# A change to a kernel

A Trainium2 kernel in raw Bass. Each change is traced through the code before it is run; then its result is given, and at the end why.

## The inputs

From the reference program:

~~~python
D_MODEL = 1024
BATCH = 1
SEQ = 512
DEPTH = 1
GRID_W = 64
CTX_LEN = 256
RET_HEADS = 4
RET_DK = D_MODEL // RET_HEADS
RET_DV = 2 * D_MODEL // RET_HEADS
RET_CHUNK = 128
DIFF_DH = 64
DIFF_HEADS = D_MODEL // (2 * DIFF_DH)
DIFF_DV = 2 * DIFF_DH
Q_BLOCK = 128
N_EXPERTS = 32
TOP_K = 4
D_FF = D_MODEL
SWIGLU_LIMIT = 7.0
SWIGLU_ALPHA = 1.702
MOE_BLOCK = 128
ROPE_BASE = 10000.0
EPS = 1e-6
RET_QK_W = RET_HEADS * RET_DK
RET_V_W = RET_HEADS * RET_DV
DIFF_QK_W = DIFF_HEADS * 2 * DIFF_DH
DIFF_V_W = DIFF_HEADS * DIFF_DV
IN_SPLITS = (RET_QK_W, RET_QK_W, RET_V_W, RET_V_W, DIFF_QK_W, DIFF_QK_W, DIFF_V_W, D_MODEL, D_MODEL)
IN_COLS = sum(IN_SPLITS)
kernel_name = "hybrid_retention_diffattn_moe_dit_block"
_drawn_inputs = setup_inputs
def setup_inputs(seed: int = 0) -> dict:
    key = jax.random.key(seed)
    ks = jax.random.split(key, 32)
    f32 = jnp.float32
    nrm = lambda k, shape, s: jax.random.normal(k, shape, f32) * s
    decay_base = jnp.asarray(np.log(2.0 ** (5 + np.arange(RET_HEADS)) - 1.0), f32)
    return {
        "x": nrm(ks[0], (BATCH, SEQ, D_MODEL), 1.0),
        "c": nrm(ks[1], (BATCH, D_MODEL), 1.0),
        "ctx": nrm(ks[2], (BATCH, CTX_LEN, D_MODEL), 1.0),
        "c_ctx": nrm(ks[3], (D_MODEL,), 1.0),
        "norm1_g": 1.0 + nrm(ks[4], (DEPTH, D_MODEL), 0.1),
        "norm2_g": 1.0 + nrm(ks[5], (DEPTH, D_MODEL), 0.1),
        "w_mod": nrm(ks[6], (DEPTH, D_MODEL, 6 * D_MODEL), 0.5 * D_MODEL ** -0.5),
        "b_mod": nrm(ks[7], (DEPTH, 6 * D_MODEL), 0.02),
        "w_in": nrm(ks[8], (DEPTH, D_MODEL, IN_COLS), D_MODEL ** -0.5),
        "ret_decay_logit": decay_base[None, None, :] + nrm(ks[9], (DEPTH, 2, RET_HEADS), 0.1),
        "ret_norm_g": 1.0 + nrm(ks[10], (DEPTH, RET_HEADS, RET_DV), 0.1),
        "diff_q_norm_g": 1.0 + nrm(ks[11], (DEPTH, DIFF_DH), 0.1),
        "diff_k_norm_g": 1.0 + nrm(ks[12], (DEPTH, DIFF_DH), 0.1),
        "diff_lambda": nrm(ks[13], (DEPTH, 4, DIFF_DH), 0.1),
        "diff_norm_g": 1.0 + nrm(ks[14], (DEPTH, DIFF_DV), 0.1),
        "w_br_ret": nrm(ks[15], (DEPTH, RET_V_W, D_MODEL), RET_V_W ** -0.5),
        "w_br_diff": nrm(ks[16], (DEPTH, DIFF_V_W, D_MODEL), DIFF_V_W ** -0.5),
        "w_out": nrm(ks[17], (DEPTH, D_MODEL, D_MODEL), D_MODEL ** -0.5),
        "router_w": nrm(ks[18], (DEPTH, D_MODEL, N_EXPERTS), D_MODEL ** -0.5),
        "router_b": nrm(ks[19], (DEPTH, N_EXPERTS), 0.01),
        "exp_w1": nrm(ks[20], (DEPTH, N_EXPERTS, D_MODEL, 2 * D_FF), D_MODEL ** -0.5),
        "exp_b1": nrm(ks[21], (DEPTH, N_EXPERTS, 2 * D_FF), 0.02),
        "exp_w2": nrm(ks[22], (DEPTH, N_EXPERTS, D_FF, D_MODEL), D_FF ** -0.5),
        "exp_b2": nrm(ks[23], (DEPTH, N_EXPERTS, D_MODEL), 0.02),
    }
def setup_inputs(seed=0):
    import zlib
    import numpy as np
    out = dict(_drawn_inputs(seed))
    spreads = {}
    factors = {'ret_norm_g': 3.147,
     'diff_q_norm_g': 5.822,
     'diff_k_norm_g': 6.012,
     'diff_lambda': 8.0,
     'diff_norm_g': 2.776,
     'router_b': 4.099,
     'exp_b1': 8.0,
     'exp_b2': 8.0}
    for name, (base, spread) in spreads.items():
        noise = np.random.default_rng([zlib.crc32(name.encode()), seed]).standard_normal(out[name].shape)
        drawn = base * np.exp(spread * noise) if base else spread * noise
        out[name] = __import__('jax').numpy.asarray(drawn.astype(out[name].dtype))
    for name, factor in factors.items():
        out[name] = (out[name] * factor).astype(out[name].dtype)
    return out
~~~

## The kernel

This version passes the check below. Parts that the changes do not touch are left out, as marked.

~~~python
from contextlib import ExitStack
import concourse.bass as bass
from concourse import mybir
F32 = mybir.dt.float32
F32R = mybir.dt.float32r
BF16 = mybir.dt.bfloat16
I32 = mybir.dt.int32
U32 = mybir.dt.uint32
ALU = mybir.AluOpType
ACT = mybir.ActivationFunctionType
AX = mybir.AxisListType
P = 128
D = 1024
KC = D // P
L = 512
LT = L // P
C = 256
CT = C // P
T = L + C
TT = T // P
COL = 512
KH = 4
NRAW = 4
NSPL = 2
ERAW = 6
ESPL = 4
RET_HEADS = 4
DK = D // RET_HEADS
# ... lines 29 to 31 left out
DH = 64
HG = 4
GROUPS = 2
N_EXPERTS = 32
TOP_K = 4
# ... lines 37 to 45 left out
RET0, RET_N = 24, 8
GA0 = RET0 + RET_N * RET_HEADS
DIFF0, DIFF_N = GA0 + 4, 8
GB0 = DIFF0 + DIFF_N * GROUPS
OUT0 = GB0 + 4
MOE0, MOE_N = OUT0 + 4, 12
C_ID = 0
C_TRI = C_ID + P
# ... lines 54 to 63 left out
N_CONST = C_EYE3 + N_EXPERTS
A_WORDS = 17920
# ... lines 66 to 68 left out
A_ACC = A_WORDS - 4096
A_PROB = 0
A_AT = 3072
A_OY, A_DV, A_DQT, A_DKT = 4608, 5632, 8704, 10752
A_ACC2 = 0
A_XN = 4096
A_GFB, A_GAB, A_A2B, A_SH2B = 8192, 9216, 10240, 11264
# ... lines 76 to 83 stand in the diff
A_XG, A_Y, A_GS, A_LS, A_TH, A_AC = 0, 1024, 2048, 2560, 3072, 9216
MOD_A = 2 * D // COL
# ... lines 86 to 88 left out
def at(i, per, k):
    return i * per + k
class Steps:
    def __init__(self, eng, sem, base=0):
        self.eng, self.sem, self.base, self.k = eng, sem, base, 0
    def did(self, ins):
        ins.then_inc(self.sem, 1)
        self.k += 1
    def wait(self):
        self.eng.wait_ge(self.sem, self.base + self.k)
def build(nc, a, scratch):
    mod_d, h2_d, list_d, acc_d, accr_d = scratch
    ctx = ExitStack()
    with ctx:
        def sb(name, shape, dt=F32):
            return ctx.enter_context(nc.sbuf_tensor(name, shape, dt))
        def sem(name):
            return ctx.enter_context(nc.semaphore(name))
        cst = sb("cst", [P, N_CONST])
# ... lines 108 to 110 left out
        hhi = sb("hhi", [P, KC, T], F32R)
        hlo = sb("hlo", [P, KC, T], F32R)
        yhi = sb("yhi", [P, KH, L], F32R)
        ylo = sb("ylo", [P, KH, L], F32R)
        ar = sb("ar", [P, A_WORDS])
        cc = sb("cc", [P, KC, 2])
# ... lines 117 to 122 left out
        half = sb("half", [P, 16])
        hsc = sb("hsc", [P, RET_HEADS, 8])
        hs = sb("hs", [P, 8])
        gqk = sb("gqk", [P, 2, DH])
        dng = sb("dng", [P, 1])
        lam = sb("lam", [P, 8])
        nmx = sb("nmx", [P, 2, 2])
        den = sb("den", [P, 2, 2])
# ... lines 131 to 135 left out
        def F(off, *shape):
            n = 1
            for s in shape:
                n *= s
            v = ar[:, off:off + n]
            if len(shape) == 1:
                return v
            names = "abc"[:len(shape)]
            return v.rearrange("p (%s) -> p %s" % (" ".join(names), " ".join(names)),
                               **{names[k]: shape[k] for k in range(len(shape) - 1)})
        ps = ctx.enter_context(nc.psum_tensor("ps", [P, 8, 512], F32))
        psf = ps[:, :, :].rearrange("p b n -> p (b n)")
        ident = cst[:, C_ID:C_ID + P]
        s_const = sem("s_const")
        s_cvec = sem("s_cvec")
# ... lines 151 to 156 left out
        s_init = sem("s_init")
        hi_made = sem("hi_made")
        lo_made = sem("lo_made")
        w_used = sem("w_used")
# ... lines 161 to 166 left out
        pool_pre = sem("pool_pre")
# ... lines 168 to 201 left out
        gg_out = sem("gg_out")
        accr_stored = sem("accr_stored")
        accr_back = sem("accr_back")
# ... lines 205 to 215 left out
        mx_done = sem("mx_done")
        p_done = sem("p_done")
# ... lines 218 to 229 left out
        bd_out = sem("bd_out")
        m_sum = sem("m_sum")
        m_hi = sem("m_hi")
        m_lo = sem("m_lo")
        vec2 = sem("vec2")
        x_again = sem("x_again")
        xn_done = sem("xn_done")
# ... lines 237 to 239 left out
        pool_t = sem("pool_t")
# ... lines 241 to 243 left out
        h2_out = sem("h2_out")
# ... lines 245 to 250 stand in the diff
        cnt_done = sem("cnt_done")
# ... lines 252 to 255 left out
        items_ready = sem("items_ready")
# ... lines 257 to 263 stand in the diff
        gathered = sem("gathered")
# ... lines 265 to 283 left out
        hh = [h[:, :, :].rearrange("p a b -> p (a b)").rearrange("p (s k n) -> p s k n", s=3, k=KH) for h in (hhi, hlo)]
# ... lines 285 to 290 stand in the diff
        nxt = sb("nxt", [P, 2], I32)
        lamt = F(A_GAP, 4, DH)
        linit = F(A_GAP + 4 * DH, N_EXPERTS, 2).bitcast(I32)
# ... lines 294 to 306 left out
        topv = R(LT, 8)
        topf = R(LT, 8)
        gate = R(LT, TOP_K)
        gsum = R(LT, 2)
        logit = R(LT, N_EXPERTS)
        onehot = R(LT * TOP_K, N_EXPERTS)
        mask3 = R(LT, 3 * N_EXPERTS)
        slot = R(LT * TOP_K)
        junk32 = R(N_EXPERTS)
        lrow = R(LT * TOP_K).bitcast(I32)
        lval = R(LT * TOP_K, 2).bitcast(I32)
# ... lines 318 to 324 stand in the diff
                hi(base, per, 0, 2 * cg + 3)
                used(base, per, 0, 2 * cg + 1)
                for f in range(4):
                    c = 4 * cg + f
                    if c >= 2:
# ... lines 330 to 356 stand in the diff
            for j in range(1, 4):
                lo(base, per, 0, j)
                if j == 3:
                    lo(base, per, 0, 4)
                if j % 2 == 1:
                    for f in range(4):
                        c = 2 * (j - 1) + f
                        dve.wait_ge(gg_tanh, done + c + 1)
                        if base == GA0:
                            if c == 0:
                                dve.wait_ge(br_out, KC * RET_HEADS)
                        elif c == 0:
                            dve.wait_ge(bd_out, KC * GROUPS)
# ... lines 370 to 375 stand in the diff
                m = base - RET0 + j - NRAW + 1
                if base == MOD0:
                    if j >= NRAW:
                        sp.wait_ge(mod_used, j - NRAW + 1)
                elif isinstance(i, int) and per * i + base - RET0 + j < NRAW:
                    sp.wait_ge(mod_used, MOD_N - NRAW + j + 1)
# ... lines 382 to 424 left out
            with sp.Fori(0, GROUPS) as g:
                diff_group(g, range(DIFF_N))
            for j in range(4):
                load(rows(w_in, (j % 2) * KH * P, GB + (j // 2) * COL), GB0, 0, 0, j)
            for j in range(4):
                load(rows(a["w_out"], (j % 2) * KH * P, (j // 2) * COL), OUT0, 0, 0, j)
            sp.wait_ge(bd_out, 16)
            sp.wait_ge(accr_stored, 16)
            sp.dma_start(F(A_ACC2, 4096), accr_d).then_inc(accr_back, 16)
            sp.wait_ge(gg_out, 16)
            for t in range(LT):
                sp.dma_start(F(A_XN, LT, D)[:, t, :], a["x"][t * P:(t + 1) * P, :]).then_inc(x_again, 16)
            sp.wait_ge(mod_stored, 32)
            for off, src in ((A_GFB, mod_d[0:1, 5 * D:6 * D]), (A_GAB, mod_d[0:1, 2 * D:3 * D]),
# ... lines 439 to 444 stand in the diff
            W1COL = (0, 2, 1, 3)
            def moe_block(e, i, j):
                jj = j % MOE_N
                one = slice(e, e + 1) if isinstance(e, int) else bass.ds(e, 1)
                if jj < 8:
                    src = a["exp_w1"][one, (jj % 2) * KH * P:(jj % 2 + 1) * KH * P,
                                      W1COL[jj // 2] * COL:(W1COL[jj // 2] + 1) * COL]
# ... lines 452 to 464 stand in the diff
            for j in range(NRAW):
                moe_block(0, 0, j)
            for t in range(LT):
                sp.wait_ge(n2_done, t + 1)
                sp.dma_start(h2_d[t * P:(t + 1) * P, :], F(A_HT, 2, D)[:, t % 2, :]).then_inc(h2_stored[t % 2], 16)
# ... lines 470 to 478 stand in the diff
                for j in range(ESPL, MOE_N):
# ... lines 480 to 493 left out
            for t in range(LT):
                sp.dma_start(F(A_XG if t == 0 else A_Y if t == 1 else A_GS if t == 2 else A_HT, D),
                             acc_d[t * P:(t + 1) * P, :]).then_inc(acc_back, 16)
# ... lines 497 to 499 left out
            sp.wait_ge(stored, 16 * LT)
# ... lines 501 to 510 stand in the diff
                           allow_slow_non_contiguous=True).then_inc(s_small, 16)
            pool.dma_start(lgx[:, :], a["ret_decay_logit"].rearrange("o n -> o n").broadcast_to((P, 8))).then_inc(s_small, 16)
            for h in range(RET_HEADS):
                pool.dma_start(hsc[:, h, 4:8], a["ret_norm_g"][h, :].rearrange("(c p) -> p c", p=P),
                           allow_slow_non_contiguous=True).then_inc(s_small, 16)
            pool.dma_start(gqk[:, 0, :], a["diff_q_norm_g"].broadcast_to((P, DH))).then_inc(s_small, 16)
            pool.dma_start(gqk[:, 1, :], a["diff_k_norm_g"].broadcast_to((P, DH))).then_inc(s_small, 16)
            pool.dma_start(dng[:, :], a["diff_norm_g"].rearrange("o p -> p o"),
                           allow_slow_non_contiguous=True).then_inc(s_small, 16)
# ... lines 520 to 527 left out
            st.did(pool.iota(linit[:, :, 0:1], [[0, N_EXPERTS]], base=L, channel_multiplier=1))
            st.wait()
# ... lines 530 to 535 stand in the diff
                hold()
                st.did(pool.tensor_scalar(sm[:, m0:m0 + n], src, 1.0 / mean, EPS, ALU.mult, ALU.add))
# ... lines 538 to 547 left out
            with pool.Fori(0, GROUPS) as g:
                for t in range(LT + TT):
                    pool.wait_ge(q_sum, at(g, LT + TT, t + 1))
                    rstd(ss[:, 0:8], 8, DH, Steps(pool, pool_d, at(g, LT + TT + LT, t))).then_inc(q_rstd, 1)
                for t in range(LT):
                    pool.wait_ge(ob_sum, at(g, LT, t + 1))
# ... lines 554 to 575 stand in the diff
            pool.wait_ge(items_ready, 1)
            pool.wait_ge(list_back, 16)
            n_items = pool.value_load(count_i[0:1, 0:1], min_val=N_EXPERTS, max_val=MAX_BLOCKS)
            def gather():
                pool.indirect_dma_start(F(A_XG, D), None, h2_d,
                                        bass.IndirectOffsetOnAxis(ap=nxt[:, 0:1], axis=0)).then_inc(gathered, 16)
# ... lines 582 to 617 left out
        def _(act):
            def hi(base, per, i, j):
                s = j % NRAW
                if not (isinstance(i, int) and per * i + base + j - RET0 < NSPL):
# ... lines 622 to 627 stand in the diff
            act.activation(lgt[:, 1, :], lgt[:, 0, :], ACT.Exp).then_inc(r_exp, 1)
            act.activation(lam[:, 2:4], lam[:, 0:2], ACT.Exp).then_inc(r_exp, 1)
            for t in range(TT):
# ... lines 631 to 633 left out
                act.activation(F(A_SQ, D), F(A_X, TT, D)[:, t, :], ACT.Square,
                               accum_out=ss[:, t:t + 1]).then_inc(x_sq, 1)
# ... lines 636 to 654 left out
            with act.Fori(0, RET_HEADS) as h:
# ... lines 656 to 679 left out
                for t in range(LT):
                    act.activation(F(A_GATE, LT, DV)[:, t, :], ps[:, 3 + t, :], ACT.Tanh,
                                   scale=0.5).then_inc(g_tanh, 1)
                for t in range(LT):
# ... lines 684 to 686 left out
                    act.activation(F(A_TMP, L), ps[:, (5 + t) % 8, :], ACT.Square,
                                   accum_out=ss[:, t:t + 1]).then_inc(o_sq, 1)
                for c in range(4):
                    act.wait_ge(yt_done, at(h, LT, LT))
                    act.activation(yhi[:, c, :], ps[:, 1 + c, :], ACT.Identity,
                                   scale=hs[:, 4 + c:5 + c]).then_inc(yt_hi, 1)
# ... lines 693 to 699 stand in the diff
                B = (DIFF0, DIFF_N, g)
                hi(*B, 2)
                hi(*B, 3)
                rawt = F(A_PROB, TT, 512)
                def tile_out(n, bank):
                    act.activation(rawt[:, n % TT, :], ps[:, bank, :], ACT.Copy).then_inc(q_raw, 1)
# ... lines 706 to 723 left out
                for t in range(TT):
                    act.activation(F(A_DV, TT, 512)[:, t, :], ps[:, (4 + t) % 8, :],
                                   ACT.Copy).then_inc(dv_out, 1)
                for t in range(TT):
                    act.wait_ge(q_turned, at(g, LT + TT, LT + t + 1))
                    act.activation(F(A_DKT, HG, T)[:, :, t * P:(t + 1) * P],
# ... lines 730 to 742 stand in the diff
                                   ACT.Copy).then_inc(at_out, 1)
                def out_squares(qt):
                    act.wait_ge(ov_done, at(g, NU, HG * qt + HG))
                    for c in range(HG):
                        ins = act.activation(F(A_OY, 2, 512)[:, 0, c * P:(c + 1) * P], ps[:, 6 + qt % 2, c * P:(c + 1) * P],
                                             ACT.Square, scale=rd[:, qt % 2, c, 0:1], accum_out=ss[:, 8 + c:9 + c])
                    ins.then_inc(ob_sum, 1)
                def y_high(qt):
                    act.wait_ge(yd_turned, at(g, LT, qt + 1))
# ... lines 752 to 762 stand in the diff
                        y_high(u // HG - 1)
                out_squares(LT - 1)
# ... lines 765 to 774 stand in the diff
                act.wait_ge(xn_done, LT + t + 1)
                if t:
                    act.wait_ge(n2_sq, t)
# ... lines 778 to 792 stand in the diff
                else:
                    act.wait_ge(e_used, at(i, MOE_N, j - ESPL + 1))
                act.wait_ge(e_loaded[j % ERAW], at(i, 16 * MOE_N // ERAW, 16 * (j // ERAW + 1)))
                act.activation(e_whi[j % ESPL], e_raw[j % ERAW], ACT.Copy).then_inc(e_hi, 1)
# ... lines 797 to 837 left out
        def _(dve):
# ... lines 839 to 885 left out
            lb = lgt[:, 0, RET_HEADS:8].unsqueeze(2)
            st.did(V.tensor_scalar(hsc[:, :, 0:1], lf, 1.0, None, ALU.mult))
            st.did(V.tensor_scalar(hsc[:, :, 1:2], lb, -1.0, None, ALU.mult))
# ... lines 889 to 894 stand in the diff
            st.did(V.tensor_scalar(lam[:, 5:6], lam[:, 4:5], -LAMBDA_INIT, None, ALU.add))
# ... lines 896 to 914 left out
            for k in range(KC):
# ... lines 916 to 918 left out
                for s, (n0, n1) in enumerate(((0, L), (L, T))):
# ... lines 920 to 922 left out
                    st.did(V.tensor_scalar(tm[:, s, 0:n1 - n0], ps[:, 2 * (k % 3) + s, 0:n1 - n0],
                                           mcols[:, 2 * s + 1, k:k + 1], mcols[:, 2 * s, k:k + 1], ALU.mult, ALU.add))
                    st.wait()
                    V.tensor_tensor(hlo[:, k, n0:n1], tm[:, s, 0:n1 - n0], hhi[:, k, n0:n1].bitcast(F32),
# ... lines 927 to 933 stand in the diff
            dve.wait_ge(mod_stored, 32)
            RS = 7
            with dve.Fori(0, RET_HEADS) as h:
# ... lines 937 to 1001 left out
                for f in range(KC):
# ... lines 1003 to 1005 left out
                    V.tensor_tensor(acc[:, f, :], acc[:, f, :], ps[:, f, :], ALU.add).then_inc(br_out, 1)
# ... lines 1007 to 1009 left out
            with dve.Fori(0, GROUPS) as g:
# ... lines 1011 to 1017 stand in the diff
                lo(*B, 3)
                rawt = F(A_PROB, TT, 512)
# ... lines 1020 to 1059 left out
                lo(*B, 7)
# ... lines 1061 to 1070 stand in the diff
                    dve.wait_ge(p_done, at(g, 2 * NU, 2 * u + 2))
                    sd.did(V.reciprocal(r, den[:, u % 2, :]))
                    sd.wait()
# ... lines 1074 to 1078 left out
                def out_tile(qt):
# ... lines 1080 to 1086 left out
                    V.tensor_tensor(heads(F(A_OY, 2, 512)[:, 1, :]), heads(ps[:, 6 + qt % 2, :]),
                                    yscale[:, :].unsqueeze(2).broadcast_to((P, HG, 2 * DH)), ALU.mult).then_inc(yd_done, 1)
                def y_low(qt):
                    dve.wait_ge(yd_hi, at(g, LT, qt + 1))
                    cols = lambda v: v[:, :, qt * P:(qt + 1) * P]
# ... lines 1092 to 1101 stand in the diff
                    if u % HG == 0 and u > HG:
# ... lines 1103 to 1107 left out
                for f in range(KC):
                    if f == 4:
                        lo(*B, 8)
# ... lines 1111 to 1129 stand in the diff
            tl.did(V.scalar_tensor_tensor(out=F(A_A2B, D), in0=F(A_A2B, D), scalar=1.0, in1=F(A_HT, D),
                                          op0=ALU.add, op1=ALU.mult))
# ... lines 1132 to 1138 stand in the diff
                                    ALU.add).then_inc(xn_done, 1)
            for t in range(LT):
# ... lines 1141 to 1146 left out
                                              op0=ALU.mult, op1=ALU.mult))
# ... lines 1148 to 1154 stand in the diff
                tl.did(V.max(topv[:, t, :], logit[:, t, :]))
# ... lines 1156 to 1168 left out
                tl.did(V.tensor_tensor(mask3[:, t, 0:32], mask3[:, t, 0:32], mask3[:, t, 32:64], ALU.add))
# ... lines 1170 to 1200 stand in the diff
            dve.wait_ge(opos_done, 1)
# ... lines 1202 to 1207 left out
            for q in range(2):
                tl.did(V.tensor_copy(items_i[0:1, q * ITEMS:q * ITEMS + N_EXPERTS], iota[0:1, :]))
                tl.did(V.tensor_copy(items_i[0:1, q * ITEMS + N_EXPERTS:(q + 1) * ITEMS],
# ... lines 1211 to 1218 stand in the diff
            actlo = ylo[:, 2:4, :].rearrange("p a (k n) -> p (a k) n", n=P)
# ... lines 1220 to 1282 left out
            for t in range(LT):
                s = F(A_XG if t == 0 else A_Y if t == 1 else A_GS if t == 2 else A_HT, D)
                V.tensor_tensor(xn[:, t, :], xn[:, t, :], s, ALU.add).then_inc(res_ready, 1)
        @block.tensor
        def _(pe):
            def mm(out, lhsT, rhs, start, stop, skip=False):
# ... lines 1289 to 1299 stand in the diff
                            if kk == 0 and ready:
# ... lines 1301 to 1307 stand in the diff
                    last.then_inc(w_used, 1)
            def branch(base, per, i, done, ready):
# ... lines 1310 to 1429 left out
            with pe.Fori(0, GROUPS) as g:
                B = (DIFF0, DIFF_N, g)
                NQ, NU = LT + TT, LT * HG
# ... lines 1433 to 1495 left out
                for u in range(NU):
# ... lines 1497 to 1503 left out
                    if u + 2 < NU:
                        pe.wait_ge(at_out, at(g, NU, u + 1))
# ... lines 1506 to 1508 left out
                pe.wait_ge(yd_lo, at(g, LT, LT))
# ... lines 1510 to 1519 stand in the diff
                    pe.wait_ge(xn_done, 8)
# ... lines 1521 to 1529 left out
                if t >= 2:
                    pe.wait_ge(m_ready, t - 1)
                for k in range(KC):
# ... lines 1533 to 1546 stand in the diff
            pe.wait_ge(flag_ready, 1)
            mm(ps[0:96, 0, 0:1], tri[0:96, 0:96], small[0:96, 0:1], True, True).then_inc(opos_done, 1)
# ... lines 1549 to 1557 left out
            bias = F(A_BIAS, 1536).bitcast(BF16)
# ... lines 1559 to 1565 left out
            pe.wait_ge(items_ready, 1)
# ... lines 1567 to 1573 stand in the diff
                        for kh in range(2):
                            j = 2 * gidx + kh
                            pe.wait_ge(e_lo, at(i, MOE_N, j + 1))
                            for kq in range(KH):
                                kk = KH * kh + kq
# ... lines 1579 to 1680 left out
        nc.dram_tensor("h2_d", (L + P, D), F32, kind="Internal").ap(),
        nc.dram_tensor("list_d", (L * N_EXPERTS, 2), I32, kind="Internal").ap(),
        nc.dram_tensor("acc_d", (L + P, D), F32, kind="Internal").ap(),
        nc.dram_tensor("accr_d", (P, 4096), F32, kind="Internal").ap(),
# ... lines 1685 to 1688 left out
~~~

## The check

Each version is built for the chip and then run in the instruction-level simulator with its race detector on. The run must end, and the outputs must be finite and agree with the reference within bounds. A version can fail by a data race, a semaphore race, a deadlock, NaN or inf, wrong values, a read of memory that it has not written, or a refusal by the build. The simulator fills memory that was never written with NaN and refuses most reads of bytes that still belong to an earlier tile.

## Change 1, to the kernel above

~~~diff
--- before.py
+++ after.py
@@ -76,8 +76,8 @@
 A_H2T = 0
 A_HT = 12288
 A_BIAS = 14336
-A_BSRC, A_BR = 10240, 1024
-A_TX = 13824
+A_BSRC, A_BR = 1024, 0
+A_TX = 13312
 A_GAP = 13312
 A_RT = 15872
 A_EW = 10240
@@ -245,6 +245,7 @@
         lg_done = sem("lg_done")
         m_ready = sem("m_ready")
         pos_done = sem("pos_done")
+        ones_made = sem("ones_made")
         g_exp = sem("g_exp")
         g_arg = sem("g_arg")
         route_ready = sem("route_ready")
@@ -257,7 +258,6 @@
         listed = sem("listed")
         list_back = sem("list_back")
         b_loaded = sem("b_loaded")
-        b_ready = sem("b_ready")
         pool_m = sem("pool_m")
         pool_tick = sem("pool_tick")
         acc_zeroed = sem("acc_zeroed")
@@ -285,6 +285,8 @@
         e_raw = [raw[:, k, :, :] for k in range(NRAW)] + [F(A_EW + k * KH * COL, KH, COL) for k in range(2)]
         e_whi = [whi[:, 0, :, :], whi[:, 1, :, :], hh[0][:, 0], hh[0][:, 1]]
         e_wlo = [wlo[:, 0, :, :], wlo[:, 1, :, :], hh[1][:, 0], hh[1][:, 1]]
+        mhi = [yhi[:, c, :] if c < KH else hhi[:, c, 0:L] for c in range(KC)]
+        mlo = [ylo[:, c, :] if c < KH else hlo[:, c, 0:L] for c in range(KC)]
         items_i = sb("items_i", [1, 2 * ITEMS], I32)
         count_i = sb("count_i", [1, 2], I32)
         cur = sb("cur", [P, 2], I32)
@@ -318,7 +320,7 @@
         listsb = R(4 * N_EXPERTS, 2).bitcast(I32)
         allone = R(P)
         block = ctx.enter_context(nc.Block())
-        def act_gate(act, hi, used, base, done):
+        def act_gate(act, hi, used, base, done, after=None):
             per = 0
             for cg in range(2):
                 hi(base, per, 0, 2 * cg + 2)
@@ -330,27 +332,28 @@
                         act.wait_ge(gg_out, done + c - 1)
                     act.activation(F(A_TMP if base == GA0 else A_OY, 2, 512)[:, c % 2, :], ps[:, c, :],
                                    ACT.Tanh, scale=0.5).then_inc(gg_tanh, 1)
-        def bias_thirds(dve, tl, bias):
+                    if after and f:
+                        after(c - 1)
+                if after:
+                    after(4 * cg + 3)
+        def bias_thirds(dve, tl, bias, c):
             V = nc.vector
             r1 = F(A_BR, D)
-            dve.wait_ge(b_loaded, 32)
-            for c in range(3):
-                cols = slice(c * 1024, (c + 1) * 1024)
-                src = F(A_BSRC, 3 * D)[0:32, cols]
-                tl.did(V.tensor_copy(bias[0:32, cols], src))
-                tl.wait()
-                tl.did(V.tensor_tensor(r1[0:32, :], src, bias[0:32, cols], ALU.subtract))
-                tl.wait()
-                tl.did(V.tensor_copy(bias[32:64, cols], r1[0:32, :]))
-                tl.wait()
-                tl.did(V.tensor_copy(src, bias[32:64, cols]))
-                tl.wait()
-                ins = V.tensor_tensor(bias[64:96, cols], r1[0:32, :], src, ALU.subtract)
-                if c < 2:
-                    tl.did(ins)
-                else:
-                    ins.then_inc(b_ready, 1)
-        def dve_gate(dve, lo, base, done):
+            if c == 0:
+                dve.wait_ge(b_loaded, 32)
+            cols = slice(c * 1024, (c + 1) * 1024)
+            src = F(A_BSRC, 3 * D)[0:32, cols]
+            tl.did(V.tensor_copy(bias[0:32, cols], src))
+            tl.wait()
+            tl.did(V.tensor_tensor(r1[0:32, :], src, bias[0:32, cols], ALU.subtract))
+            tl.wait()
+            tl.did(V.tensor_copy(bias[32:64, cols], r1[0:32, :]))
+            tl.wait()
+            tl.did(V.tensor_copy(src, bias[32:64, cols]))
+            tl.wait()
+            tl.did(V.tensor_tensor(bias[64:96, cols], r1[0:32, :], src, ALU.subtract))
+            tl.wait()
+        def dve_gate(dve, lo, base, done, summed=None, low=None):
             V = nc.vector
             acc = F(A_ACC, KC, L)
             per = 0
@@ -370,6 +373,12 @@
                         V.scalar_tensor_tensor(out=acc[:, c, :],
                                                in0=F(A_TMP if base == GA0 else A_OY, 2, 512)[:, c % 2, :], scalar=1.0,
                                                in1=acc[:, c, :], op0=ALU.add, op1=ALU.mult).then_inc(gg_out, 1)
+                        if summed:
+                            summed(c)
+                            if f:
+                                low(c - 1)
+                    if low:
+                        low(2 * (j - 1) + 3)
         @block.sync
         def _(sp):
             def load(src, base, per, i, j, cols=COL):
@@ -439,6 +448,10 @@
                              (A_A2B, mod_d[0:1, 4 * D:5 * D]), (A_SH2B, mod_d[0:1, 3 * D:4 * D]),
                              (A_HT, a["norm2_g"])):
                 sp.dma_start(F(off, D), src.broadcast_to((P, D))).then_inc(vec2, 16)
+            sp.wait_ge(m_sum, KC)
+            bsrc = F(A_BSRC, 3 * D)
+            sp.dma_start(bsrc[0:N_EXPERTS, 0:2 * D], a["exp_b1"]).then_inc(b_loaded, 16)
+            sp.dma_start(bsrc[0:N_EXPERTS, 2 * D:3 * D], a["exp_b2"]).then_inc(b_loaded, 16)
             sp.wait_ge(m_lo, KC)
             sp.dma_start(rw[:, :, :], a["router_w"].rearrange("(k p) n -> p k n", p=P)).then_inc(vec2, 16)
             sp.dma_start(rb[:, :], a["router_b"].broadcast_to((P, N_EXPERTS))).then_inc(vec2, 16)
@@ -452,13 +465,10 @@
                 else:
                     src = a["exp_w2"][one, (jj - 8) // 2 * KH * P:((jj - 8) // 2 + 1) * KH * P,
                                       (jj % 2) * COL:(jj % 2 + 1) * COL]
-                if isinstance(i, int) and j < ERAW:
-                    if j < NRAW:
-                        sp.wait_ge(hi_made, OUT0 - RET0 + j + 1)
-                        sp.wait_ge(lo_made, OUT0 - RET0 + j + 1)
-                    else:
-                        sp.wait_ge(b_ready, 1)
-                else:
+                if isinstance(i, int) and j < NRAW:
+                    sp.wait_ge(hi_made, OUT0 - RET0 + j + 1)
+                    sp.wait_ge(lo_made, OUT0 - RET0 + j + 1)
+                elif not isinstance(i, int) or j >= ERAW:
                     sp.wait_ge(e_lo, at(i, MOE_N, j - ERAW + 1))
                 sp.dma_start(e_raw[j % ERAW], src.rearrange("o (k p) n -> p (o k) n", p=P)).then_inc(
                     e_loaded[j % ERAW], 16)
@@ -470,9 +480,6 @@
             for k in range(2):
                 sp.wait_ge(h2_stored[k], 16 * LT // 2)
             sp.wait_ge(h2_turned, 2 * LT)
-            bsrc = F(A_BSRC, 3 * D)
-            sp.dma_start(bsrc[0:N_EXPERTS, 0:2 * D], a["exp_b1"]).then_inc(b_loaded, 16)
-            sp.dma_start(bsrc[0:N_EXPERTS, 2 * D:3 * D], a["exp_b2"]).then_inc(b_loaded, 16)
             for j in range(NRAW, MOE_N + ESPL):
                 moe_block(j // MOE_N, 0, j)
             with sp.Fori(1, N_EXPERTS - 1) as i:
@@ -501,10 +508,6 @@
         @block.gpsimd
         def _(pool):
             st = Steps(pool, pool_pre)
-            pool.dma_start(cc[:, :, 0:1], a["c"].rearrange("o (k p) -> p k o", p=P),
-                           allow_slow_non_contiguous=True).then_inc(s_cvec, 16)
-            pool.dma_start(cc[:, :, 1:2], a["c_ctx"].rearrange("(o k p) -> p k o", p=P, o=1),
-                           allow_slow_non_contiguous=True).then_inc(s_cvec, 16)
             pool.dma_start(cst[:, :], a["consts"]).then_inc(s_const, 16)
             pool.dma_start(F(A_BMOD, 6 * D)[0:2, :], a["b_mod"].broadcast_to((2, 6 * D))).then_inc(s_bmod, 16)
             pool.dma_start(mcols[:, 4, :], a["norm1_g"].rearrange("o (k p) -> p (o k)", p=P),
@@ -530,6 +533,11 @@
             for b in range(4):
                 pool.dma_start(list_d[b * P * N_EXPERTS:(b + 1) * P * N_EXPERTS, :].rearrange(
                     "(p e) w -> p (e w)", e=N_EXPERTS), linit[:, :, :].rearrange("p e w -> p (e w)")).then_inc(s_init, 16)
+            st.did(pool.memset(F(A_ACC, 4096), 0.0))
+            st.wait()
+            pool.dma_start(h2_d[L:L + P, :], F(A_ACC, D)).then_inc(s_init, 16)
+            for t in range(LT + 1):
+                pool.dma_start(acc_d[t * P:(t + 1) * P, :], F(A_ACC, D)).then_inc(s_init, 16)
             def hold():
                 pool.sem_inc(pool_tick, 1)
             def rstd(src, n, mean, st, out=None, m0=0):
@@ -554,22 +562,15 @@
                     rstd(ss[:, 8:12], HG, 2 * DH, Steps(pool, pool_d, at(g, LT + TT + LT, LT + TT + t)),
                          out=rs[:, 8:12]).then_inc(ob_rstd, 1)
             pool.wait_ge(m_lo, KC)
-            pool.memset(allone, 1.0)
+            pool.memset(allone, 1.0).then_inc(ones_made, 1)
             for t in range(LT):
                 pool.wait_ge(n2_sq, t + 1)
                 rstd(ss[:, t:t + 1], 1, D, Steps(pool, pool_t, t), out=rs[:, t:t + 1], m0=t).then_inc(n2_rstd, 1)
-            pool.wait_ge(cnt_done, 1)
-            stt = Steps(pool, pool_t, LT)
-            stt.did(pool.memset(F(A_XG, D), 0.0))
-            stt.wait()
-            pool.dma_start(h2_d[L:L + P, :], F(A_XG, D)).then_inc(s_init, 16)
-            for t in range(LT + 1):
-                pool.dma_start(acc_d[t * P:(t + 1) * P, :], F(A_XG, D)).then_inc(s_init, 16)
-            pool.wait_ge(route_ready, 1)
-            pool.wait_ge(s_init, 16 * (4 + 2 + LT))
-            for n in range(LT * TOP_K):
-                pool.indirect_dma_start(list_d, bass.IndirectOffsetOnAxis(ap=lrow[:, n:n + 1], axis=0),
-                                        lval[:, n, :], None).then_inc(listed, 16)
+            for t in range(LT):
+                pool.wait_ge(route_ready, t + 1)
+                for n in range(t * TOP_K, (t + 1) * TOP_K):
+                    pool.indirect_dma_start(list_d, bass.IndirectOffsetOnAxis(ap=lrow[:, n:n + 1], axis=0),
+                                            lval[:, n, :], None).then_inc(listed, 16)
             pool.wait_ge(listed, 16 * LT * TOP_K)
             pool.dma_start(listsb[:, :, :].rearrange("p (b e) w -> p b (e w)", b=4),
                            list_d.rearrange("(b p e) w -> p b (e w)", p=P, e=N_EXPERTS)).then_inc(list_back, 16)
@@ -622,6 +623,10 @@
                     act.wait_ge(w_used, at(i, per, base - RET0 + j - NSPL + 1))
                 act.wait_ge(raw_loaded[s], at(i, 16 * per // NRAW, 16 * (base // NRAW + j // NRAW + 1)))
                 act.activation(whi[:, j % NSPL, :, :], raw[:, s, :, :], ACT.Copy).then_inc(hi_made, 1)
+            act.dma_start(cc[:, :, 0:1], a["c"].rearrange("o (k p) -> p k o", p=P),
+                          allow_slow_non_contiguous=True).then_inc(s_cvec, 16)
+            act.dma_start(cc[:, :, 1:2], a["c_ctx"].rearrange("(o k p) -> p k o", p=P, o=1),
+                          allow_slow_non_contiguous=True).then_inc(s_cvec, 16)
             act.wait_ge(s_cvec, 32)
             act.activation(ct[:, :, :], cc[:, :, :], ACT.Tanh, scale=0.5).then_inc(c_tanh, 1)
             act.wait_ge(r_arg, 1)
@@ -693,7 +698,6 @@
                 hi(*B, 8)
                 hi(*B, 9)
             act_gate(act, hi, used, GA0, 0)
-            act.wait_ge(s_init, 16 * 4)
             act.wait_ge(gg_out, KC)
             act.dma_start(accr_d, F(A_ACC, 4096)).then_inc(accr_stored, 16)
             with act.Fori(0, GROUPS) as g:
@@ -730,13 +734,12 @@
                                    ps[:, 2 + t % 2, :].rearrange("p (c n) -> p c n", c=HG),
                                    ACT.Copy).then_inc(q_out, 1)
                 NU = LT * HG
-                def softmax(u):
-                    act.wait_ge(mx_done, at(g, NU, u + 1))
-                    for s in range(2):
-                        act.activation(F(A_PROB, 2, 2, T)[:, u % 2, s, :],
-                                       psf[:, (u % 2) * 1536 + s * T:(u % 2) * 1536 + (s + 1) * T],
-                                       ACT.Exp, bias=nmx[:, u % 2, s:s + 1], scale=DH ** -0.5,
-                                       accum_out=den[:, u % 2, s:s + 1]).then_inc(p_done, 1)
+                def softmax(u, s):
+                    act.wait_ge(mx_done, at(g, 2 * NU, 2 * u + s + 1))
+                    act.activation(F(A_PROB, 2, 2, T)[:, u % 2, s, :],
+                                   psf[:, (u % 2) * 1536 + s * T:(u % 2) * 1536 + (s + 1) * T],
+                                   ACT.Exp, bias=nmx[:, u % 2, s:s + 1],
+                                   accum_out=den[:, u % 2, s:s + 1]).then_inc(p_done, 1)
                 def turned_out(u):
                     act.wait_ge(at_turned, at(g, NU, u + 1))
                     act.activation(F(A_AT, 2, T)[:, u % 2, :], psf[:, (u % 2) * 1536:(u % 2) * 1536 + T],
@@ -752,11 +755,14 @@
                     act.activation(yhi[:, :, qt * P:(qt + 1) * P],
                                    ps[:, 6 + qt % 2, :].rearrange("p (c n) -> p c n", c=HG),
                                    ACT.Identity, scale=dng[:, 0:1]).then_inc(yd_hi, 1)
-                softmax(0)
+                softmax(0, 0)
+                softmax(0, 1)
                 for u in range(NU):
+                    if u + 1 < NU:
+                        softmax(u + 1, 0)
                     turned_out(u)
                     if u + 1 < NU:
-                        softmax(u + 1)
+                        softmax(u + 1, 1)
                     if u % HG == 0 and u:
                         out_squares(u // HG - 1)
                     if u % HG == 3 and u > HG:
@@ -765,10 +771,12 @@
                 y_high(LT - 1)
                 hi(*B, 8)
                 hi(*B, 9)
-            act_gate(act, hi, used, GB0, 8)
-            for c in range(KC):
+            def merged_high(c):
                 act.wait_ge(m_sum, c + 1)
-                act.activation(hhi[:, c, 0:L], F(A_ACC, KC, L)[:, c, :], ACT.Copy, scale=0.5).then_inc(m_hi, 1)
+                if c == KH:
+                    act.wait_ge(w_used, OUT0 - RET0)
+                act.activation(mhi[c], F(A_ACC, KC, L)[:, c, :], ACT.Copy, scale=0.5).then_inc(m_hi, 1)
+            act_gate(act, hi, used, GB0, 8, merged_high)
             for j in range(2, 4):
                 hi(OUT0, 0, 0, j)
             for t in range(LT):
@@ -778,15 +786,18 @@
                 act.activation(F(A_ACC2, D), F(A_XN, LT, D)[:, t, :], ACT.Square,
                                accum_out=ss[:, t:t + 1]).then_inc(n2_sq, 1)
             act.wait_ge(n2_sq, LT)
+            def gate_exp(t):
+                act.wait_ge(g_arg, t + 1)
+                act.activation(gate[:, t, :], topv[:, t, 4:8], ACT.Exp,
+                               accum_out=gsum[:, t, 0:1]).then_inc(g_exp, 1)
             for t in range(LT):
                 for q in range(2):
                     act.wait_ge(h2_turned, 2 * t + q + 1)
                     act.activation(F(A_H2T, KC, L)[:, 4 * q:4 * q + 4, t * P:(t + 1) * P],
                                    ps[:, q, :].rearrange("p (c n) -> p c n", c=4), ACT.Copy).then_inc(h2_out, 1)
-            act.wait_ge(g_arg, LT)
-            for t in range(LT):
-                act.activation(gate[:, t, :], topv[:, t, 4:8], ACT.Exp,
-                               accum_out=gsum[:, t, 0:1]).then_inc(g_exp, 1)
+                if t:
+                    gate_exp(t - 1)
+            gate_exp(LT - 1)
             def hi_e(i, j):
                 if isinstance(i, int):
                     act.wait_ge(w_used, MOE0 - RET0)
@@ -889,6 +900,7 @@
             st.did(V.tensor_scalar(hsc[:, :, 2:3], lf, float(C), None, ALU.mult))
             st.did(V.tensor_scalar(hsc[:, :, 3:4], lb, float(L), None, ALU.mult))
             st.did(V.tensor_scalar(hsc[:, :, 4:8], hsc[:, :, 4:8], 0.5, None, ALU.mult))
+            st.did(V.tensor_scalar(gqk[:, 0, :], gqk[:, 0, :], DH ** -0.5, None, ALU.mult))
             st.did(V.tensor_scalar(dng[:, :], dng[:, :], 1.0 - LAMBDA_INIT, None, ALU.mult))
             st.did(V.tensor_tensor(lam[:, 4:5], lam[:, 3:4], lam[:, 2:3], ALU.subtract))
             st.wait()
@@ -927,7 +939,7 @@
                                     ALU.subtract).then_inc(h_lo, 1)
             mod_row(11)
             acc = F(A_ACC, KC, L)
-            st.did(V.memset(acc[:, 0:KC, :], 0.0))
+            dve.wait_ge(s_init, 16 * (4 + 2 + LT))
             dve.wait_ge(h_lo, 2 * KC)
             st.wait()
             lo(RET0, RET_N, 0, 0)
@@ -1011,7 +1023,7 @@
                 B = (DIFF0, DIFF_N, g)
                 NQ = LT + TT
                 NU = LT * HG
-                DS = 8 * 7 + 2 * 2 + 3 * NU + LT
+                DS = 8 * 7 + 2 * 2 + 2 * NU + LT
                 sd = Steps(dve, d_step, g * DS)
                 lo(*B, 1)
                 lo(*B, 2)
@@ -1061,10 +1073,9 @@
                 def biggest(u):
                     dve.wait_ge(s_done, at(g, NU, u + 1))
                     s0 = (u % 2) * 1536
-                    sd.did(V.tensor_reduce(nmx[:, u % 2, :], psf[:, s0:s0 + 2 * T].rearrange(
-                        "p (s n) -> p s n", s=2), AX.X, ALU.max))
-                    sd.wait()
-                    V.tensor_scalar(nmx[:, u % 2, :], nmx[:, u % 2, :], -(DH ** -0.5), None, ALU.mult).then_inc(mx_done, 1)
+                    for s in range(2):
+                        V.tensor_reduce(nmx[:, u % 2, s:s + 1], psf[:, s0 + s * T:s0 + (s + 1) * T], AX.X, ALU.max,
+                                        negate=True).then_inc(mx_done, 1)
                 def combine(u):
                     pr = F(A_PROB, 2, 2, T)[:, u % 2]
                     r = rd[:, u // HG % 2, u % HG, :]
@@ -1092,10 +1103,8 @@
                     V.scalar_tensor_tensor(out=cols(ylo), in0=ps[:, 6 + qt % 2, :].rearrange("p (c n) -> p c n", c=HG),
                                            scalar=dng[:, 0:1], in1=cols(yhi).bitcast(F32), op0=ALU.mult,
                                            op1=ALU.subtract).then_inc(yd_lo, 1)
-                biggest(0)
                 for u in range(NU):
-                    if u + 1 < NU:
-                        biggest(u + 1)
+                    biggest(u)
                     combine(u)
                     if u % HG == 2 and u > HG:
                         out_tile(u // HG - 1)
@@ -1111,19 +1120,23 @@
                     branch_ready(*B, bd_done, f)
                     V.tensor_tensor(acc[:, f, :], acc[:, f, :], ps[:, f, :], ALU.add).then_inc(bd_out, 1)
                 assert sd.k == DS, sd.k
-            dve_gate(dve, lo, GB0, 8)
             tl = Steps(dve, tail)
-            dve.wait_ge(accr_back, 16)
-            dve.wait_ge(gg_out, 16)
             acc2 = F(A_ACC2, KC, L)
-            for c in range(KC):
+            def merged(c):
+                if c == 0:
+                    dve.wait_ge(accr_back, 16)
+                dve.wait_ge(gg_out, KC + c + 1)
                 V.tensor_tensor(acc[:, c, :], acc[:, c, :], acc2[:, c, :], ALU.add).then_inc(m_sum, 1)
-            for c in range(KC):
+            def merged_low(c):
                 dve.wait_ge(m_hi, c + 1)
-                V.scalar_tensor_tensor(out=hlo[:, c, 0:L], in0=acc[:, c, :], scalar=0.5, in1=hhi[:, c, 0:L].bitcast(F32),
+                V.scalar_tensor_tensor(out=mlo[c], in0=acc[:, c, :], scalar=0.5, in1=mhi[c].bitcast(F32),
                                        op0=ALU.mult, op1=ALU.subtract).then_inc(m_lo, 1)
+            dve_gate(dve, lo, GB0, 8, merged, merged_low)
+            bias = F(A_BIAS, 1536).bitcast(BF16)
+            dve.wait_ge(m_lo, KC)
             for j in range(1, 4):
                 lo(OUT0, 0, 0, j)
+                bias_thirds(dve, tl, bias, j - 1)
             xn = F(A_XN, LT, D)
             dve.wait_ge(x_again, 16 * LT)
             dve.wait_ge(vec2, 16 * 7)
@@ -1132,7 +1145,9 @@
             for c in range(2):
                 dve.wait_ge(w_used, OUT0 - RET0 + 2 * c + 2)
                 for t in range(LT):
-                    tmpx = F(A_TX, 4, COL)[:, t, :]
+                    tmpx = F(A_TX, 2, COL)[:, t % 2, :]
+                    if 4 * c + t >= 2:
+                        dve.wait_ge(xn_done, 4 * c + t - 1)
                     tl.did(V.tensor_tensor(tmpx, ps[:, 4 * c + t, :], F(A_GAB, D)[:, c * COL:(c + 1) * COL], ALU.mult))
                     tl.wait()
                     V.tensor_tensor(xn[:, t, c * COL:(c + 1) * COL], xn[:, t, c * COL:(c + 1) * COL], tmpx,
@@ -1148,7 +1163,7 @@
                 tl.wait()
                 V.tensor_tensor(ht, ht, F(A_SH2B, D), ALU.add).then_inc(n2_done, 1)
             iota = cst[:, C_IOTA:C_IOTA + N_EXPERTS]
-            for t in range(LT):
+            def choose(t):
                 dve.wait_ge(lg_done, t + 1)
                 tl.did(V.tensor_tensor(logit[:, t, :], ps[:, 2 + t % 2, 0:N_EXPERTS], rb[:, :], ALU.add))
                 tl.wait()
@@ -1170,31 +1185,29 @@
                 tl.wait()
                 tl.did(V.tensor_copy(mask3[:, t, 32:64], mask3[:, t, 0:32]))
                 V.tensor_copy(mask3[:, t, 64:96], mask3[:, t, 0:32]).then_inc(m_ready, 1)
-            tl.wait()
-            for t in range(LT):
+            lvf = lval[:, :, :].bitcast(F32)
+            def place(t):
+                n0, n1 = t * TOP_K, (t + 1) * TOP_K
                 dve.wait_ge(g_exp, t + 1)
                 tl.did(V.reciprocal(gsum[:, t, 1:2], gsum[:, t, 0:1]))
-            tl.wait()
-            lvf = lval[:, :, :].bitcast(F32)
-            for t in range(LT):
-                tl.did(V.tensor_scalar(lvf[:, t * TOP_K:(t + 1) * TOP_K, 1:2], gate[:, t, :].unsqueeze(2),
-                                       gsum[:, t, 1:2], None, ALU.mult))
-                tl.did(V.tensor_copy(lval[:, t * TOP_K:(t + 1) * TOP_K, 0:1],
+                tl.wait()
+                tl.did(V.tensor_scalar(lvf[:, n0:n1, 1:2], gate[:, t, :].unsqueeze(2), gsum[:, t, 1:2], None, ALU.mult))
+                tl.did(V.tensor_copy(lval[:, n0:n1, 0:1],
                                      cst[:, C_TOK + t:C_TOK + t + 1].unsqueeze(1).broadcast_to((P, TOP_K, 1))))
-            dve.wait_ge(pos_done, LT)
-            for t in range(LT):
-                for k in range(TOP_K):
-                    n = t * TOP_K + k
+                dve.wait_ge(pos_done, t + 1)
+                for n in range(n0, n1):
                     tl.wait()
                     tl.did(V.tensor_tensor_reduce(out=junk32[:, :], in0=onehot[:, n, :], in1=ps[:, 4 + t, 0:N_EXPERTS],
                                                   scale=1.0, scalar=0.0, op0=ALU.mult, op1=ALU.add,
                                                   accum_out=slot[:, n:n + 1]))
-            tl.wait()
-            tl.did(V.tensor_scalar(slot[:, :], slot[:, :], float(N_EXPERTS), None, ALU.mult))
-            tl.wait()
-            V.tensor_tensor(lrow[:, :].rearrange("p (t k) -> p t k", k=TOP_K),
-                            slot[:, :].rearrange("p (t k) -> p t k", k=TOP_K), topf[:, :, 0:TOP_K],
-                            ALU.add).then_inc(route_ready, 1)
+                tl.wait()
+                V.scalar_tensor_tensor(out=lrow[:, n0:n1], in0=slot[:, n0:n1], scalar=float(N_EXPERTS),
+                                       in1=topf[:, t, 0:TOP_K], op0=ALU.mult, op1=ALU.add).then_inc(route_ready, 1)
+            for t in range(LT):
+                choose(t)
+                if t:
+                    place(t - 1)
+            place(LT - 1)
             dve.wait_ge(cnt_done, 1)
             V.tensor_scalar(small[0:96, 0:1], ps[0:96, 0, 0:1], cst[0:96, C_THR:C_THR + 1], None,
                             ALU.is_gt).then_inc(flag_ready, 1)
@@ -1211,8 +1224,6 @@
                                      ps[0:1, 0, q * (OVER + 1):(q + 1) * (OVER + 1)]))
             V.tensor_scalar(count_i[0:1, 0:1], ps[0:1, 0, 2 * (OVER + 1):2 * (OVER + 1) + 1], float(N_EXPERTS), None,
                             ALU.add).then_inc(items_ready, 1)
-            bias = F(A_BIAS, 1536).bitcast(BF16)
-            bias_thirds(dve, tl, bias)
             xthi = yhi[:, 0:2, :].rearrange("p a (k n) -> p (a k) n", n=P)
             xtlo = yhi[:, 2:4, :].rearrange("p a (k n) -> p (a k) n", n=P)
             acthi = ylo[:, 0:2, :].rearrange("p a (k n) -> p (a k) n", n=P)
@@ -1289,11 +1300,14 @@
                 return pe.matmul(out, lhsT, rhs, start=start, stop=stop, skip_group_check=skip)
             def split_ready(base, per, i, j):
                 pe.wait_ge(lo_made, at(i, per, base - RET0 + j + 1))
-            def proj_tokens(base, per, i, j0, tiles, bank, ready=None, xh=None, xl=None):
-                xh, xl = xh or hhi, xl or hlo
+            def proj_tokens(base, per, i, j0, tiles, bank, ready=None, half=None, xh=None, xl=None):
+                xh = xh or [hhi[:, k, :] for k in range(KC)]
+                xl = xl or [hlo[:, k, :] for k in range(KC)]
                 for kh in range(2):
                     j = j0 + kh
                     split_ready(base, per, i, j)
+                    if half:
+                        half(kh)
                     for kq in range(KH):
                         kk = KH * kh + kq
                         for t in range(tiles):
@@ -1301,7 +1315,7 @@
                                 ready(t)
                             o = ps[:, bank(t), :]
                             wh, wl = whi[:, j % NSPL, kq, :], wlo[:, j % NSPL, kq, :]
-                            lh, ll = xh[:, kk, t * P:(t + 1) * P], xl[:, kk, t * P:(t + 1) * P]
+                            lh, ll = xh[kk][:, t * P:(t + 1) * P], xl[kk][:, t * P:(t + 1) * P]
                             mm(o, lh, wh, kk == 0, False)
                             mm(o, lh, wl, False, False)
                             last = mm(o, ll, wh, False, kk == KC - 1)
@@ -1510,10 +1524,20 @@
                 branch(*B, bd_done, lambda c: None)
                 pe.wait_ge(bd_out, at(g, KC, 8))
             gates(GB0, lambda c: None)
-            pe.wait_ge(gg_out, 16)
-            pe.wait_ge(m_lo, KC)
-            proj_tokens(OUT0, 0, 0, 0, LT, lambda t: t)
-            proj_tokens(OUT0, 0, 0, 2, LT, lambda t: 4 + t)
+            pe.wait_ge(gg_out, 12)
+            def half_ready(c):
+                pe.wait_ge(m_lo, KH if c == 0 else KC)
+            proj_tokens(OUT0, 0, 0, 0, LT, lambda t: t, half=half_ready, xh=mhi, xl=mlo)
+            proj_tokens(OUT0, 0, 0, 2, LT, lambda t: 4 + t, xh=mhi, xl=mlo)
+            tri = cst[:, C_TRI:C_TRI + P]
+            pe.wait_ge(pool_pre, 1)
+            def places(t):
+                pe.wait_ge(m_ready, t + 1)
+                if t == 0:
+                    pe.wait_ge(ones_made, 1)
+                for s in range(t):
+                    mm(ps[:, 4 + t, 0:N_EXPERTS], allone, mask3[:, s, 0:32], s == 0, False)
+                mm(ps[:, 4 + t, 0:N_EXPERTS], tri, mask3[:, t, 0:32], t == 0, True).then_inc(pos_done, 1)
             for t in range(LT):
                 pe.wait_ge(n2_done, t + 1)
                 if t == 0:
@@ -1533,14 +1557,9 @@
                     last = mm(ps[:, 2 + t % 2, 0:N_EXPERTS], F(A_H2T, KC, L)[:, k, t * P:(t + 1) * P], rw[:, k, :],
                               k == 0, k == KC - 1)
                 last.then_inc(lg_done, 1)
-            tri = cst[:, C_TRI:C_TRI + P]
-            pe.wait_ge(pool_pre, 1)
-            for t in range(LT):
-                pe.wait_ge(m_ready, t + 1)
-                for s in range(t):
-                    mm(ps[:, 4 + t, 0:N_EXPERTS], allone, mask3[:, s, 0:32], s == 0, False)
-                last = mm(ps[:, 4 + t, 0:N_EXPERTS], tri, mask3[:, t, 0:32], t == 0, True)
-                last.then_inc(pos_done, 1)
+                if t:
+                    places(t - 1)
+            places(LT - 1)
             for t in range(LT):
                 last = mm(ps[0:96, 0, 0:1], mask3[:, t, :], ones[:, 0:1], t == 0, t == LT - 1)
             last.then_inc(cnt_done, 1)
@@ -1567,7 +1586,6 @@
             n_items = pe.value_load(count_i[0:1, 0:1], min_val=N_EXPERTS, max_val=MAX_BLOCKS)
             pe.wait_ge(gathered, 16)
             turn_x()
-            pe.wait_ge(b_ready, 1)
             with pe.Fori(0, MAX_BLOCKS) as i:
                 with pe.If(i < n_items):
                     def up(gidx):
~~~

### Trace

1. Inventory in diff order.
- Constants: A_BSRC 1024, A_BR 0, A_TX 13312. Semaphore `ones_made` is added and `b_ready` removed. `mhi`/`mlo` are views of yhi/ylo (c<4) and hhi/hlo (c>=4).
- `act_gate` gains `after`. `bias_thirds` runs one third per call. `dve_gate` gains `summed` and `low` inside its j loop.
- sync: bias loads move to after `m_sum` KC; `moe_block` loses its `b_ready` wait.
- gpsimd: the cc loads move to the scalar queue. Zeroing of acc_d and h2_d[L:] moves to the start, through A_ACC. The listing goes per tile.
- scalar: `softmax(u, s)` is split, `merged_high` enters the gate, `gate_exp` is interleaved.
- vector: gqk is scaled, the memset of acc becomes a wait on `s_init`, `biggest` makes two negated reduces, DS changes, `merged`/`merged_low` enter the gate, there are two tmpx slots, and `choose`/`place` are interleaved.
- tensor: `half`, list operands, and `places` interleaved with the logits.

2. Arena. Bias source is 1024..4096 and `r1` is 0..1024, both in A_ACC2 (0..4096). The load waits `m_sum` KC, so every acc2 read is over. The bias destination 14336..15872 lies in acc (13824..17920), and `dve.wait_ge(m_lo, KC)` precedes its writes. Both are closed.

3. tmpx at 13312..14336 overlaps F(A_HT, 2, D) tile 1. Its slot reuse waits `xn_done, 4*c+t-1`: at c=0, t=2 that is 1, at c=1, t=3 it is 6. Tile 1 is written after tile 0's steps with their `tl.wait()`, issued behind the eighth xn add. norm2_g fills 12288..13312 only. No overlap is live.
e_raw[4:6] at 10240..14336 is loaded after h2_stored and h2_turned. The bias source is no longer there, so dropping the `b_ready` wait before that load costs nothing.

4. Early zeroing. Pool memsets 13824..17920. linit ends at 13312+256+64=13632, below it. The other early users of A_ACC stand in left-out lines (A_BMOD's offset, for one), so this is not decided. Ten DMAs (4+1+5) give 160 = 16*(4+2+4), which the vector engine awaits. That count agrees, and the wait on `pool` for s_init is covered through route_ready.

5. Softmax. DS loses one `sd.did` per unit: 3*NU becomes 2*NU, consistent. `mx_done` reaches 2*NU per group and the act wait is 2u+s+1. gqk's q row is scaled by DH**-0.5, replacing `scale=` and the -(DH**-0.5) factor, so values agree.
Order: act at u waits `softmax(u+1, 0)`, needing biggest(u+1), which follows combine(u), which needs p_done 2u+2 from softmax(u,1), already issued. No cycle here.

6. Do the two engines share a bank? For u=0, s=0 covers words 0..767 (banks 0, 1) and s=1 covers 768..1535 (banks 1, 2). `mx_done` 1 releases act's Exp over banks 0 and 1 while the vector reduce for s=1 reads banks 1 and 2. Nothing orders them. The Trainium skill's PSUM page counts read against read in one bank and quadrant as a collision.
On timing, the reduce leaves bank 1 after 256 elements (about 267 ns at 0.96 GHz), while act reads 512 elements of bank 0 first (about 427 ns). Actual same-cycle contact is unlikely, and both are reads, so no data changes. This stays a possible fault, dependent on how reads of a shared bank are judged.

7. Gate, act side. `after` indices: cg=0 gives 0,1,2,3 and cg=1 gives 4..7. mhi[0..3] is yhi, last read by the diff branch and covered by bd_out. mhi[4] waits `w_used, OUT0 - RET0`, so GB0's reads of hhi are finished; hi(GB0,5) already needed that count.

8. Gate, vector side. j runs 1, 2, 3. j=1: `lo(base, per, 0, 1)`, then c=0..3 with `summed(c)`. Only afterwards does j=2 call lo(GB0,2), and j=3 lo(GB0,3) and lo(GB0,4). merged(0), inside j=1 at c=0, now executes `dve.wait_ge(accr_back, 16)`. Formerly that wait stood after the whole gate. Who supplies accr_back?

9. The sync queue issues, in unchanged order: GB0 loads j=0..3; `load(rows(a["w_out"], ...), OUT0, 0, 0, j)` for j=0..3; `wait_ge(bd_out, 16)`; `wait_ge(accr_stored, 16)`; then the `accr_d` DMA with `.then_inc(accr_back, 16)`. What does the OUT0 load at j=2 need?
It reuses raw slot 2, held by GB0 weight 2, with `m = base - RET0 + j - NRAW + 1` = (GB0+4)-RET0+2-4+1 = GB0-RET0+3. That is the count made once GB0's j=2 is split. The wait line using m is among the left-out lines. `moe_block` displays the same protocol for the same slots: `hi_made` and `lo_made` both to `OUT0 - RET0 + j + 1`. The low split must read raw as well as whi, so the slot is not free before lo(GB0,2).

10. Following the cycle:
- Vector stands in merged(0) at accr_back >= 16, having made lo(GB0,0) and lo(GB0,1).
- Sync passes OUT0 j=0 (needs GB0 split 0) and j=1 (needs split 1), then stands at j=2 needing lo_made for GB0 split 2.
- lo(GB0,2) is behind merged(0) on the vector queue.
- accr_back is behind OUT0 j=2 and j=3 on the sync queue.
No other engine increments accr_back or makes lo(GB0,2). The act engine then stalls in merged_high(0) on m_sum, and tensor in split_ready for GB0 j=2. The cycle holds on every schedule.

11. Remaining places. `half_ready` waits m_lo 4 then 8, matching kh. `pe.wait_ge(gg_out, 12)` frees banks 0..3, and m_lo KC precedes banks 4..7 being written. `places(t)` uses bank 4+t, free after xn_done 8. The interleaving choose(t), place(t-1) with logits(t), places(t-1) and gate_exp(t-1) moves forward: lg_done t+1 needs m_ready t-1 only. Per-tile lrow = slot*32 + topf matches the former two steps. None of these adds an earlier fault.

12. Weighing. The deadlock between vector (accr_back) and sync (OUT0 load 2) is certain from the slot protocol. The shared-bank reads of step 6 occur earlier in the run but are only possibly reported, being read against read. The forecast is that the kernel runs through the diff groups and hangs at the start of the second gate.

Verdict before the run: it deadlocks (chance of passing: 3 in 100).

### Result

The version failed with a data race.

~~~text
PsumBankConflict: PSUM bank conflict (core 0): Activation READ(ps) and the earlier DVE READ(ps) both use PSUM bank 1, partitions 0-31, and nothing orders them: the earlier instruction is DVE instruction #423 and engine Activation is only synchronized with DVE instructions through #422.
Prior Instruction I-2573 : DVE TensorReduce out=[dt.float32@nmx_set+1:[[4, 128], [1, 1]]] in=[dt.float32@ps_set+768:[[4096, 128], [1, 768]]] op=AluOpType.max axis=AxisListType.X negate=True  update:S[mx_done]++1
Current Instruction I-1378 : ACT Activation wait:S[mx_done]>=R[Activation_tmp_1375] out=[dt.float32@ar_set:[[17920, 128], [1, 768]], dt.float32@den_set:[[4, 128], [1, 1]]] in=[dt.float32@ps_set:[[4096, 128], [1, 768]], dt.float32@nmx_set:[[4, 128], [1, 1]], 1, 0] func=ActivationFunctionType.Exp  update:S[p_done]++1
~~~

## Trying a fix

Step 6 found this: mx_done from DVE #422, the first reduce, releases the Exp over words 0..767, while DVE #423 reads from word 768; both use bank 1. Each Exp must await both reduces. Step 10's accr_back cycle lies behind it; sending that DMA before the OUT0 loads breaks it.

~~~diff
--- before.py
+++ after.py
@@ -436,9 +436,9 @@
             for j in range(4):
                 load(rows(w_in, (j % 2) * KH * P, GB + (j // 2) * COL), GB0, 0, 0, j)
-            for j in range(4):
-                load(rows(a["w_out"], (j % 2) * KH * P, (j // 2) * COL), OUT0, 0, 0, j)
             sp.wait_ge(bd_out, 16)
             sp.wait_ge(accr_stored, 16)
             sp.dma_start(F(A_ACC2, 4096), accr_d).then_inc(accr_back, 16)
+            for j in range(4):
+                load(rows(a["w_out"], (j % 2) * KH * P, (j // 2) * COL), OUT0, 0, 0, j)
             sp.wait_ge(gg_out, 16)
             for t in range(LT):
@@ -736,5 +736,5 @@
                 NU = LT * HG
                 def softmax(u, s):
-                    act.wait_ge(mx_done, at(g, 2 * NU, 2 * u + s + 1))
+                    act.wait_ge(mx_done, at(g, 2 * NU, 2 * u + 2))
                     act.activation(F(A_PROB, 2, 2, T)[:, u % 2, s, :],
                                    psf[:, (u % 2) * 1536 + s * T:(u % 2) * 1536 + (s + 1) * T],
~~~

Waiting for 2u+2 puts both reduces of a unit before either Exp, and no count changes. The accr_d load keeps both its waits and needs no OUT0 load: bd_out 16 rests on the diff groups and the GB0 loads already issued, so merged(0) can go on to lo(GB0, 2). The remaining risk is an ordering fault in the interleaved gate or routing, or in left-out lines, since the run never reached them. Chance of passing: 73 in 100.

The patched version passed the check.

The pass confirms the `mx_done` order. `2 * u + 2` cures the conflict in the simulator, and was not run on a chip. It gives up overlapping the first Exp with the second reduce. "no count changes" holds for increments; the s = 0 wait rises by one, while s = 1 already awaited both. That the `accr_back` cycle "lies behind it" rests on a left-out wait; no run tested that hunk alone.

## Why change 1 failed

The rule is the Trainium skill's PSUM page: no two of the three engines may touch one bank and quadrant in the same cycle, reads against reads included. The checker demands an order for every such pair. Odd u has the same overlap in bank 4. Before the change, `sd.wait()` and the later `tensor_scalar`, which alone raised the semaphore, protected these reads.

On a chip a collision brings status 1004 and mostly wrong read data.

The trace in hindsight. Step 6 found the exact pair, then lowered it with "both are reads, so no data changes". That is false: the PSUM page says colliding readers mostly get wrong data. Step 12 ranked it as "only possibly reported" below the deadlock. Whether the accesses share a cycle was treated as the test, yet this check fails on missing order. The diff groups also run before the second gate, so the conflict is met first.

The deadlock of steps 8 to 10 was not run. Steps 10 and 12 called it certain, although step 9 had noted that the deciding wait line is left out. The slot protocol printed in `moe_block` makes it likely.

To carry over. When a PSUM reduction is split so that another engine starts on the first part, compute the banks of each part: here the two 768-word parts share a bank, and unordered reads of it by two engines in one quadrant already fail the check. Rank such a pair by the missing order, not by estimated timing.
